# A change to a kernel

A Trainium2 kernel in Tile. Each change is traced through the code before it is run; then its result is given, and at the end why.

## The inputs

From the reference program:

~~~python
D_MODEL = 1024
BATCH = 1
SEQ = 1024
DEPTH = 1
RET_HEADS = 4
RET_DK = 256
RET_DV = 512
RET_CHUNK = 128
RET_QK_W = RET_HEADS * RET_DK
RET_V_W = RET_HEADS * RET_DV
ATT_GROUPS = ((128, 1), (512, 4), (2048, 16))
N_ATT_GROUPS = len(ATT_GROUPS)
ATT_HEADS_PER_GROUP = 4
ATT_HEAD_DIM = 128
ATT_GROUP_W = ATT_HEADS_PER_GROUP * ATT_HEAD_DIM
N_ATT_HEADS = N_ATT_GROUPS * ATT_HEADS_PER_GROUP
REL_BUCKETS = 32
REL_MAX_DIST = 2048
D_FF = 4 * D_MODEL
N_BRANCHES = 2
RMS_EPS = 1e-6
GN_EPS = 1e-5
ROPE_BASE = 10000.0
IN_SIZES = ([RET_QK_W, RET_QK_W, RET_V_W, RET_V_W]
            + [ATT_GROUP_W] * (3 * N_ATT_GROUPS)
            + [D_MODEL] * N_BRANCHES)
IN_COLS = sum(IN_SIZES)
IN_OFFSETS = [sum(IN_SIZES[:i + 1]) for i in range(len(IN_SIZES) - 1)]
kernel_name = "hybrid_retention_dilated_attn_block"
_drawn_inputs = setup_inputs
def setup_inputs(seed: int = 0) -> dict:
    key = jax.random.key(seed)
    ks = jax.random.split(key, 18)
    nrm = jax.random.normal
    f32 = jnp.float32
    return {
        "x": nrm(ks[0], (BATCH, SEQ, D_MODEL), f32),
        "c": nrm(ks[1], (BATCH, D_MODEL), f32),
        "w_ada": nrm(ks[2], (DEPTH, D_MODEL, 6 * D_MODEL), f32) * D_MODEL ** -0.5,
        "b_ada": nrm(ks[3], (DEPTH, 6 * D_MODEL), f32) * 0.02,
        "norm1_g": 1.0 + 0.02 * nrm(ks[4], (DEPTH, D_MODEL), f32),
        "w_in": nrm(ks[5], (DEPTH, D_MODEL, IN_COLS), f32) * D_MODEL ** -0.5,
        "rel_bias": nrm(ks[6], (REL_BUCKETS, N_ATT_HEADS), f32) * 0.5,
        "ret_gn_g": 1.0 + 0.02 * nrm(ks[7], (DEPTH, RET_V_W), f32),
        "ret_gn_b": 0.02 * nrm(ks[8], (DEPTH, RET_V_W), f32),
        "w_ret_out": nrm(ks[9], (DEPTH, RET_V_W, D_MODEL), f32) * RET_V_W ** -0.5,
        "w_att_out": nrm(ks[10], (DEPTH, ATT_GROUP_W, D_MODEL), f32) * ATT_GROUP_W ** -0.5,
        "w_o": nrm(ks[11], (DEPTH, D_MODEL, D_MODEL), f32) * D_MODEL ** -0.5,
        "norm2_g": 1.0 + 0.02 * nrm(ks[12], (DEPTH, D_MODEL), f32),
        "w_ff1": nrm(ks[13], (DEPTH, D_MODEL, D_FF), f32) * D_MODEL ** -0.5,
        "w_ff2": nrm(ks[14], (DEPTH, D_FF, D_MODEL), f32) * D_FF ** -0.5,
        "norm_f_g": 1.0 + 0.02 * nrm(ks[15], (D_MODEL,), f32),
    }
def setup_inputs(seed=0):
    import zlib
    import numpy as np
    out = dict(_drawn_inputs(seed))
    spreads = {}
    factors = {'norm1_g': 5.291,
     'ret_gn_g': 21.418,
     'ret_gn_b': 21.525,
     'norm2_g': 13.749,
     'norm_f_g': 21.063,
     'rel_bias': 14.762}
    for name, (base, spread) in spreads.items():
        noise = np.random.default_rng([zlib.crc32(name.encode()), seed]).standard_normal(out[name].shape)
        drawn = base * np.exp(spread * noise) if base else spread * noise
        out[name] = __import__('jax').numpy.asarray(drawn.astype(out[name].dtype))
    for name, factor in factors.items():
        out[name] = (out[name] * factor).astype(out[name].dtype)
    return out
~~~

## The kernel

This version passes the check below. Parts that the changes do not touch are left out, as marked.

~~~python
import math
from contextlib import ExitStack
import numpy as np
import concourse.bass as bass
import concourse.tile as tile
from concourse import mybir
from concourse._compat import with_exitstack
F32 = mybir.dt.float32
F32R = mybir.dt.float32r
AF = mybir.ActivationFunctionType
ALU = mybir.AluOpType
AX = mybir.AxisListType
P = 128
D = 1024
S = 1024
NK = D // P
H = 4
C = 128
NC = S // C
DV = 512
DFF = 4096
# ... lines 22 to 31 left out
CS_ONE = 140
CS_MH = 141
CS_W = 149
VC_N1 = 0
VC_N2 = 8
VC_NF = 16
VC_BADA = 24
VC_GNG = 72
VC_GNB = 88
VC_W = 104
class Steps:
# ... lines 43 to 48 stand in the diff
        nc = self.nc
        flat = [ld for loads, _, _ in self.steps for ld in loads]
        raws = {}
        state = {"issued": 0, "used": 0, "hold": len(flat)}
        def issue(hold=None):
            state["hold"] = hold or state["hold"]
            while state["issued"] < min(state["hold"], state["used"] + self.depth):
                i = state["issued"]
                raw = self.pool.tile([P, 1024], F32, tag="raw", name=f"raw{i}")
                src = flat[i][0]
                nc.sync.dma_start(raw if len(src.shape) == 2 else raw.rearrange("p (a b) -> p a b", a=src.shape[1]), src)
                raws[i] = raw
                state["issued"] += 1
        results = [[] for _ in self.steps]
        def weights_of(s):
            return sum(getattr(p, "weight", False) for _, p in self.steps[s][0])
        def prepare(s, room, only=False):
            if s >= len(self.steps):
                return
            loads = self.steps[s][0]
            while len(results[s]) < len(loads):
                prep = loads[len(results[s])][1]
                if getattr(prep, "weight", False):
                    if room == 0:
                        return
# ... lines 74 to 83 stand in the diff
            args = [r for r in results[s] if r is not None]
            if manual:
                body(lambda room=3 - mine: prepare(s + 1, room), *args)
            else:
                room = 3 - max(mine, 1)
                for t in (s + 1, s + 2):
                    if t < len(self.steps) and room > 0:
                        done = sum(getattr(p, "weight", False) for _, p in self.steps[t][0][:len(results[t])])
                        prepare(t, room - done, t == s + 2)
                        room -= weights_of(t)
                        if len(results[t]) < len(self.steps[t][0]):
                            break
                body(*args)
@with_exitstack
def block_kernel(ctx, tc, io, stop=None, dbg=None):
    nc = tc.nc
    ctx.enter_context(tc.manual_schedule())
    def fv(t):
        return t.bitcast(F32)
    dram = ctx.enter_context(tc.tile_pool(name="dram", bufs=1, space=bass.MemoryType.DRAM))
    cst = ctx.enter_context(tc.tile_pool(name="cst", bufs=1))
    wraw = ctx.enter_context(tc.tile_pool(name="wraw", bufs=3))
    whl = ctx.enter_context(tc.tile_pool(name="whl", bufs=3))
    psum = ctx.enter_context(tc.tile_pool(name="psum", bufs=2, space=bass.MemoryType.PSUM))
    def ps_mm(name):
        return psum.tile([P, 2, 512], F32, tag="mm", bufs=2, name=name)
    def ps_s(name, shape=(P, 512)):
        return psum.tile(list(shape), F32, tag="s", bufs=4, name=name)
    vec = cst.tile([P, VC_W], F32, name="vec")
    ct = cst.tile([P, CS_W], F32, name="ct")
# ... lines 114 to 119 stand in the diff
    SH1, SC1, G1, SH2, SC2, G2 = (8 * i for i in range(6))
    steps = Steps(nc, wraw, 3)
    def split_w(raw):
        hi = whl.tile([P, 1024], F32R, tag="wh", name=raw.name + "h")
        lo = whl.tile([P, 1024], F32R, tag="wl", name=raw.name + "l")
        nc.scalar.copy(hi, raw)
# ... lines 126 to 139 stand in the diff
    right0 = r0.enter_context(tc.tile_pool(name="right0", bufs=1, side="right"))
    cb = right0.tile([P, 1024], F32, name="cb")
    hpool_ctx = ExitStack()
    hpool = hpool_ctx.enter_context(tc.tile_pool(name="hpool", bufs=1))
    hh = [hpool.tile([P, S], F32R, name=f"hh{k}") for k in range(NK)]
    hl = [hpool.tile([P, S], F32R, name=f"hl{k}") for k in range(NK)]
    def halves(h, l):
        return [(h[:, :512], l[:, :512]), (h[:, 512:], l[:, 512:])]
    hx = [halves(hh[k], hl[k]) for k in range(NK)]
    decay = right0.tile([P, H * C], F32, name="decay")
    cs = right0.tile([P, 2, S], F32, name="cossin")
    st_ctx = ExitStack()
    spool = st_ctx.enter_context(tc.tile_pool(name="spool", bufs=1))
    xt = [spool.tile([P, S], F32, name=f"xt{k}") for k in range(NK)]
    rb1 = spool.tile([P, S], F32, name="rb1")
    bias_d = [[dram.tile([P, 384], F32, name=f"biasd{g}_{a}") for a in range(4)] for g in range(3)]
    early = []
    def early_mod():
        i = len(early)
        if i < 16:
            t = spool.tile([P, 1024], F32, tag="em", bufs=9, name=f"em{i}")
            nc.sync.dma_start(t, io["w_ada"][(SC1, SH1)[i % 2] + i // 2])
            early.append(t)
    def rstd_rows(acc, name, pool):
        nb = acc.shape[1] // P
        ss = ps_s(name + "ss")
        for b in range(nb):
            nc.tensor.matmul(ss[:, b:b + 1], acc[:, b * P:(b + 1) * P], ones, start=True, stop=True)
        rs = pool.tile([P, 8], F32, tag="rs", bufs=2, name=name + "rs")
        nc.vector.tensor_scalar(rs[:, :nb], ss[:, :nb], 1.0 / D, RMS_EPS, op0=ALU.mult, op1=ALU.add)
        nc.gpsimd.tensor_tensor(rs[:, :nb], rs[:, :nb], mhalf[:, :nb], op=ALU.pow)
        return rs
    def rstd_bcast(rs, b0, nb, name):
        rb = ps_s(name + "rb")
        for b in range(nb):
            nc.tensor.matmul(rb[:, b * P:(b + 1) * P], rs[:, b0 + b:b0 + b + 1].to_broadcast([P, P]),
                             ident, start=True, stop=True)
        return rb[:, :nb * P]
    bs1 = spool.tile([P, NK], F32, name="bs1")
    rel = spool.tile([P, 12], F32, name="rel")
    onehot = spool.tile([P, 3 * 384], F32, name="onehot")
    rows = spool.tile([P, 12, 384], F32, name="rows")
    crow = spool.tile([P, S], F32, tag="sq", bufs=2, name="crow")[:1]
# ... lines 183 to 190 stand in the diff
        nc.gpsimd.memset(onehot, 0.0)
        nc.sync.dma_start(crow, io["c"])
        nc.sync.dma_start(rel[:32], io["rel_bias"])
        for k in range(NK):
            nc.sync.dma_start(xt[k], io["xT"][k])
            if k == 2:
                nc.sync.dma_start(onehot[:33], io["onehot"])
        nc.sync.dma_start(ct, io["cst"])
        issue(1)
        early_mod()
        early_mod()
        nc.sync.dma_start(vec, io["vec"])
        issue(2)
        early_mod()
        early_mod()
        issue(3)
        for _ in range(5):
            early_mod()
        pc = ps_mm("pc")
# ... lines 210 to 226 left out
        rs = [rstd_rows(acc1[:, j * 512:(j + 1) * 512], f"n1{j}", spool) for j in range(2)]
# ... lines 228 to 242 left out
        first[i] = ps_s(f"pb{i}")
# ... lines 244 to 263 left out
    def mod_prep(i):
        def prep(raw):
            nc.vector.scalar_tensor_tensor(raw, raw, 1.0, cb, op0=ALU.mult, op1=ALU.mult,
                                           accum_out=mods[:, i:i + 1])
            nc.vector.tensor_add(mods[:, i:i + 1], mods[:, i:i + 1], vec[:, VC_BADA + i:VC_BADA + i + 1])
# ... lines 269 to 271 left out
    def h1_scale(k):
        sh = mods[:, SH1 + k:SH1 + k + 1]
# ... lines 274 to 282 left out
    def proj_mm(ps, w, ks=range(NK)):
        outs = ps if isinstance(ps, list) else [ps[:, 0, :], ps[:, 1, :]]
# ... lines 285 to 291 left out
        for i, _ in enumerate(gen):
# ... lines 293 to 296 left out
        for _ in gen:
# ... lines 298 to 300 left out
        for i, _ in enumerate(main):
# ... lines 302 to 307 left out
    R = {}
    def open_ret():
        st_ctx.close()
        R["p"] = ret_ctx.enter_context(tc.tile_pool(name="ret", bufs=1, reuse_waits="tile"))
        R["state"] = R["p"].tile([P, 2, DV], F32, name="state")
        R["sh"] = R["p"].tile([P, 2, DV], F32R, name="stateh")
# ... lines 314 to 323 left out
    def flat(ps):
        return ps.rearrange("p a b -> p (a b)")
    def rot1(h, i, ps, t=slice(0, S)):
# ... lines 327 to 330 left out
    def rot2(h, i, ps):
        qk = hd["qk"]
        t3, t4 = vtile(f"t3_{h}{i}"), vtile(f"t4_{h}{i}")
# ... lines 334 to 338 left out
        hi, lo = etile(raw.name + "vh", F32R), etile(raw.name + "vl", F32R)
# ... lines 340 to 342 left out
    def jit_qk(h, c):
        p = R["p"]
        src = hd["qk"][:, :, c * C:(c + 1) * C]
# ... lines 346 to 349 left out
    def s_kt(h, c):
        p = R["p"]
        t = hd["j", c]
        ps = ps_s(f"sT{h}{c}")
        for i in range(2):
            nc.tensor.matmul(ps[:, :2 * C], t[:, 0, 2 + i, :], t[:, :, i, :], start=i == 0, stop=False,
                             skip_group_check=True)
            nc.tensor.matmul(ps[:, :C], t[:, 1, 2 + i, :], t[:, 0, i, :], start=False, stop=i == 1,
                             skip_group_check=True)
# ... lines 359 to 378 left out
    def v_mm(ps, wv, c):
        tok = slice(c * C, (c + 1) * C)
        for k in range(NK):
            w = wv[k // 2]
            ws = slice((k % 2) * 512, (k % 2) * 512 + 512)
# ... lines 384 to 403 left out
        hd["on"] = [etile(f"on{h}{e}") for e in range(4)]
    def on_T(h, c):
        po = ps_s(f"oT{h}{c}", (P, 4, P))
        on = hd["o", c]
# ... lines 408 to 411 left out
    def u_final(h):
        for e in range(4):
            i = h * 4 + e
            t = hd["on"][e]
            nc.scalar.activation(t, t, AF.Identity, scale=vec[:, VC_GNG + i:VC_GNG + i + 1],
                                 bias=vec[:, VC_GNB + i:VC_GNB + i + 1])
            (nc.gpsimd if e % 2 == 0 else nc.vector).tensor_mul(t, t, hd["srg"][e])
            nc.sync.dma_start(u_d[i], t)
    def chunk(h, c, ahead, w=None):
# ... lines 421 to 426 left out
        ks = range(4 * (c % 2), 4 * (c % 2) + 4)
        vh, vl = hd["v"][c]
        st, sh, sl = R["state"], R["sh"], R["sl"]
# ... lines 430 to 469 left out
        on = p.tile([P, DV], F32, tag="on", bufs=1, name=f"onm{h}{c}")
# ... lines 471 to 477 left out
    def wsplit(ap):
        return ap, split_w
# ... lines 480 to 523 left out
        hi = whl.tile([P, 1024], F32R, tag="wh", name=raw.name + "h")
        lo = whl.tile([P, 1024], F32R, tag="wl", name=raw.name + "l")
        nc.scalar.copy(hi, raw)
        first["w"] = hi, lo
        first["low"] = lambda: nc.vector.tensor_sub(lo, raw, fv(hi))
# ... lines 529 to 535 left out
        for j, ps in enumerate(first["ps"][2]):
# ... lines 537 to 540 left out
        def body(w):
            ps = ps_mm(f"qkp{h}{which}{i}")
            if which == 0 and i == 0:
                proj_mm(ps, w, range(0, 4))
                on_T(h - 1, NC - 1)
                proj_mm(ps, w, range(4, 8))
                u_final(h - 1)
                new_head(h)
            else:
                proj_mm(ps, w)
            (rot1, rot2)[i](h, which, ps)
# ... lines 552 to 555 left out
        def body(*ws):
            v_proj(h, ws)
# ... lines 558 to 560 left out
        def body(*ws):
            for c in range(NC):
                ps = ps_s(f"av{g}{c}")
                v_mm(ps, ws, c)
                if c % 2 == 0:
                    t = vtile(f"av{g}{c}")
                o = t[:, DV * (c % 2):DV * (c % 2) + DV]
                nc.scalar.copy(o, ps)
                nc.sync.dma_start(va_d[g][c * C:(c + 1) * C], o)
# ... lines 570 to 584 left out
    A = {}
    att_ctx = ExitStack()
    right_ctx = ExitStack()
    def open_att():
        ret_ctx.close()
        r0.close()
        A["r1"] = right_ctx.enter_context(tc.tile_pool(name="right1", bufs=1, side="right", reuse_waits="tile"))
        A["p"] = att_ctx.enter_context(tc.tile_pool(name="att", bufs=1, reuse_waits="tile"))
# ... lines 593 to 626 left out
    def bias_load(pair):
        bt = A["p"].tile([P, 1280], F32, tag="bias", name=f"bias{pair}")
        A["bias"] = bt
        for g in range(3):
            for a in range(2):
                src = bias_d[g][2 * pair + a]
                if g < 2:
                    dst = bt[:, 512 * g + 256 * a:512 * g + 256 * a + 256]
                    off, w = 127, 256
                else:
                    dst = bt[:, 1024 + 128 * a:1024 + 128 * a + 128]
# ... lines 638 to 646 left out
    def att_q(pair, g, a, w, ps, is_q):
        t = "q" if is_q else "k"
        hi, lo = ring(f"{t}h{pair}{g}{a}"), ring(f"{t}l{pair}{g}{a}")
        src, h_, l_ = by_blocks(ps, g), shaped(hi, g), shaped(lo, g)
# ... lines 651 to 656 left out
        A[t, g, a] = (hi, lo)
# ... lines 658 to 662 left out
        for bank in SB[g]:
# ... lines 664 to 715 left out
    def v_prep(pair, g, j):
        def prep(raw):
            if g == 0:
                hi, lo = (A["r1"].tile([P, S], F32R, tag="att", bufs=8, name=f"{n}{pair}{g}{j}") for n in ("vh", "vl"))
            else:
                hi, lo = ring(f"vh{pair}{g}{j}"), ring(f"vl{pair}{g}{j}")
            nc.scalar.copy(hi, raw)
            nc.vector.tensor_sub(lo, raw, fv(hi))
            A["v", g, j] = (hi, lo)
# ... lines 725 to 781 left out
    PT = {
# ... lines 783 to 790 left out
        for i, (q, half, k) in enumerate(bank):
# ... lines 792 to 798 left out
    def pv_mm(g, a, bank, pt, acc, seen):
        ph, pl = pt
        runs = []
        for i, (q, half, k) in enumerate(bank):
# ... lines 803 to 806 left out
        for i, q, k, n in runs:
# ... lines 808 to 811 left out
            first = bk not in seen
# ... lines 813 to 827 left out
            ah = A["r1"].tile([P, S], F32R, tag="att", bufs=8, name=f"ah{h}")
            al = A["r1"].tile([P, S], F32R, tag="att", bufs=8, name=f"al{h}")
# ... lines 830 to 832 left out
    def pv(pair, *groups):
        items = [(g, a, bank) for g in groups for a in range(2) for bank in PT[g]]
# ... lines 835 to 855 left out
    def weave_pv(main, n, pair, *groups):
        parts, waits = sum(4 * len(PT[g]) for g in groups), 2 * len(groups) + 1
# ... lines 858 to 867 left out
    def att_step(pair, i, is_q):
        g, a = combos[i]
        def body(*args):
# ... lines 871 to 883 left out
            elif i > 0 and is_q:
                last = combos[i - 1]
# ... lines 886 to 898 left out
    def cover_step(pair, n):
        i = 4 * pair + n
        def body(w):
            ps = ps_mm(f"gate0{i}")
            gen = proj_gen(ps, w)
            if n == 0:
                weave(gen, 6, scores_gen(pair, *combos[-1]), len(SB[2]), lag=2, rest=False)
                drain(gen)
                scores_end(pair, *combos[-1])
                stats_out(pair, 2)
            elif n == 1:
                drain(at(gen, 5, lambda: weights(pair)))
            elif n == 2:
                for a in range(2):
                    pscale(0, a)
                for j in range(4):
                    gen = at(gen, 3 + j, (lambda j: lambda: pscale(1 + j // 2, j % 2))(j))
                drain(gen)
            else:
                weave_pv(gen, NK - 1, pair, 0)
            if n == 3:
                t = A["r1"].tile([P, S], F32, tag="att", bufs=8, name=f"g0{i}s")
            else:
                t = ring(f"g0{i}s", F32)
            nc.scalar.activation(t, flat(ps), AF.Sigmoid)
            nc.sync.dma_start(gate_d[i], t)
# ... lines 925 to 927 left out
    for pair in range(2):
        for i, (g, a) in enumerate(combos):
            for is_q, src in ((True, io["w_aq"]), (False, io["w_ak"])):
                more = v_loads(0, 1 if is_q else 2) if i == 0 and pair == 1 else []
                steps.add(att_step(pair, i, is_q), [wsplit(src[g * 4 + 2 * pair + a])] + more,
                          manual=i == 0 and pair == 1)
        for n in range(4):
            steps.add(cover_step(pair, n), [wsplit(io["w_gate"][4 * pair + n])] + (v_loads(pair, 0) if n == 3 else []))
    G = {}
    gate_ctx = ExitStack()
    mh_ctx = ExitStack()
    def gate_step(b, i):
        def body(*args):
            w = args[-1]
            ps = ps_mm(f"gate{b}{i}")
            if i == 0:
                weave_pv(at(proj_gen(ps, w), 5, args[0]), NK - 1, 1, 1, 2)
                att_ctx.close()
                G["p"] = gate_ctx.enter_context(
                    tc.tile_pool(name="gates", bufs=1, side="right", reuse_waits="tile"))
            else:
                proj_mm(ps, w)
            t = G["p"].tile([P, S], F32, tag=f"g{b}", bufs=8, name=f"g{b}{i}")
            nc.scalar.activation(t, flat(ps), AF.Sigmoid)
            G[b, i] = t
            for j in {0: (), 7: (6, 7)}.get(i, (i - 1,)):
                G[0, j] = G["p"].tile([P, S], F32, tag="g0", bufs=8, name=f"g0{j}")
                nc.sync.dma_start(G[0, j], gate_d[j])
            if i == 7:
                open_mh()
        return body
    for i in range(8):
        steps.add(gate_step(1, i), [wsplit(io["w_gate"][8 + i])] + (v_loads(1, 1) + v_loads(1, 2) if i == 0 else []),
                  manual=i == 0)
    def open_mh():
        hpool_ctx.close()
        G["mh"] = mh_ctx.enter_context(tc.tile_pool(name="mh", bufs=1, reuse_waits="tile"))
# ... lines 965 to 970 stand in the diff
        def prep(raw):
            if h % 2 == 0:
                r = []
                for j in range(2):
                    s = raw[:, 512 * j:512 * j + 512]
                    hi, lo = mh(f"uh{h}{e}{j}"), mh(f"ul{h}{e}{j}")
                    nc.scalar.copy(hi, s)
                    nc.vector.tensor_sub(lo, s, fv(hi))
                    r.append((hi, lo))
            else:
                hi = A["r1"].tile([P, S], F32R, tag="att", bufs=8, name=f"uh{h}{e}")
                lo = A["r1"].tile([P, S], F32R, tag="att", bufs=8, name=f"ul{h}{e}")
                nc.scalar.copy(hi, raw)
                nc.vector.tensor_sub(lo, raw, fv(hi))
                r = halves(hi, lo)
            G["u", h, e] = r
        return prep
    def k4_mm(ps, w, f, xs):
        for k in range(4):
            mm3([ps[:, 0, :], ps[:, 1, :]], wk(w, 4 * f + k), xs[k], k == 0, k == 3)
    def att_out_step(j):
        def body(w):
            xs = [halves(*A["att", h]) for h in range(4)]
            for f in range(2):
                ps = ps_mm(f"ao{j}{f}")
                k4_mm(ps, w, f, xs)
                m = G[1, 2 * j + f]
                nc.vector.tensor_mul(m, m, flat(ps))
        return body
    def ret_out_step(h, j):
        def body(w):
            xs = [G["u", h, e] for e in range(4)]
            for f in range(2):
                i = 2 * j + f
                ps = ps_mm(f"ro{h}{j}{f}")
                k4_mm(ps, w, f, xs)
                m, sg = G[1, i], G[0, i]
                t = G["mp"].tile([P, S], F32, tag="rl", bufs=2, name=f"rt{h}{i}")
                nc.vector.tensor_mul(t, flat(ps), sg)
                (nc.vector if h == H - 1 else nc.gpsimd).tensor_add(m, m, t)
                if h == H - 1:
                    r = []
                    for hf in range(2):
                        s = m[:, 512 * hf:512 * hf + 512]
                        hi, lo = mh(f"mh{i}{hf}"), mh(f"ml{i}{hf}")
                        nc.scalar.copy(hi, s)
                        nc.vector.tensor_sub(lo, s, fv(hi))
                        r.append((hi, lo))
                    G["m", i] = r
            if h == H - 1 and j > 0:
                x1_load(2 * j - 2)
                x1_load(2 * j - 1)
        return body
    behind = []
    for j in range(4):
        steps.add(att_out_step(j), [wsplit(io["w_att_out"][j])] + behind)
        behind = [(u_d[j], u_prep(0, j))]
    for h in range(H):
# ... lines 1029 to 1037 stand in the diff
        if f == 0:
            acc = pool.tile([P, 512], F32, tag="nacc", bufs=2, name=f"acc{key}")[:, :n]
            nc.scalar.activation(acc, x, AF.Square)
            G["acc", key] = acc
        else:
            sq = pool.tile([P, 512], F32, tag="nsq", bufs=2, name=f"sq{key}{f}")[:, :n]
            nc.scalar.activation(sq, x, AF.Square)
            (nc.vector if f == 7 else nc.gpsimd).tensor_add(G["acc", key], G["acc", key], sq)
    def wo_step(hf, f):
        def body(w):
# ... lines 1048 to 1053 stand in the diff
                mm3([ps], wk(w, k), [G["m", k][hf]], k == 0, k == NK - 1)
            if hf == 1 and f == 2:
                G["rs"] = rstd_rows(G["acc", "n20"], "n20", G["mp"])
            if hf == 1 and f == 3:
# ... lines 1058 to 1131 stand in the diff
            for f in range(2):
                i = 2 * j + f
                ps = ps_mm(f"f2{c}{i}")
                k4_mm(ps, w, f, xs)
                x = G["x1", i]
                nc.vector.scalar_tensor_tensor(x, flat(ps), mods[:, G2 + i:G2 + i + 1], x, op0=ALU.mult, op1=ALU.add)
        return body
    RUNS = ((0, 512), (512, 256), (768, 256))
    WL = {}
    def last_prep(j):
        def prep(raw):
            for f in range(2):
                src = raw[:, 512 * f:512 * f + 512]
                hi, lo = mh(f"wlh{j}{f}"), mh(f"wll{j}{f}")
                nc.scalar.copy(hi, src)
                nc.vector.tensor_sub(lo, src, fv(hi))
                WL[2 * j + f] = (hi, lo)
        return prep
    def ff2_last(r, j):
        t0, n = RUNS[r]
        hs = slice(t0, t0 + n)
        def body():
# ... lines 1154 to 1178 left out
    def fin_rows(r):
        G["rs", r] = rstd_rows(G["acc", f"nf{r}"], f"nf{r}", G["mp"])
    def fin_bcast(r):
        G["rb", r] = rstd_bcast(G["rs", r], 0, RUNS[r][1] // P, f"nf{r}")
    def fin_out(r, tiles):
        t0, n = RUNS[r]
        hs = slice(t0, t0 + n)
        for i in tiles:
            if i % 2 == 0:
                G["fo", r] = staging(r, i)
            o = G["fo", r]
            nc.vector.scalar_tensor_tensor(o[:, i % 2, :], G["x1", i][:, hs], vec[:, VC_NF + i:VC_NF + i + 1],
                                           G["rb", r], op0=ALU.mult, op1=ALU.mult)
            if i % 2 == 1:
                nc.sync.dma_start(io["out"][i - 1:i + 1].rearrange("f p t -> p f t")[:, :, hs], o)
    def staging(r, i):
        n = RUNS[r][1]
        if n == 512:
            t = G["mp"].tile([P, 1024], F32, tag="rl", bufs=2, name=f"out{r}{i}")
        else:
# ... lines 1199 to 1218 stand in the diff
    right_ctx.close()
# ... lines 1220 to 1225 stand in the diff
    return np.ascontiguousarray(t).reshape(k // 512 * 4, P, 1024)
def _vcols(w, width):
    n = w.shape[1] // width
    kk = 1024 // width
    t = w.reshape(NK // kk, kk, P, n, width).transpose(3, 0, 2, 1, 4)
    return np.ascontiguousarray(t).reshape(n * (NK // kk), P, 1024)
def _vec(v):
    return np.asarray(v).reshape(-1, P).T
def _constants():
    f = np.float32
    half = 128
    inv = (f(10000.0) ** (-np.arange(half, dtype=f) / f(half))).astype(f)
    ang = inv[:, None] * np.arange(S, dtype=f)[None, :]
    cossin = np.stack([np.cos(ang), np.sin(ang)], axis=1).astype(f)
    cst = np.zeros((P, CS_W), f)
    decay = np.zeros((P, H * C), f)
    cst[:, CS_ID:CS_ID + P] = np.eye(P, dtype=f)
    i = np.arange(C, dtype=np.float64)
# ... lines 1244 to 1266 left out
def pack(x, c, w_ada, b_ada, norm1_g, w_in, rel_bias, ret_gn_g, ret_gn_b,
         w_ret_out, w_att_out, w_o, norm2_g, w_ff1, w_ff2, norm_f_g):
    A = np.asarray
    w = A(w_in)[0]
    att = w[:, 6144:10752].reshape(1024, 3, 3, 512)
    a = {
        "xT": np.ascontiguousarray(A(x)[0].T).reshape(NK, P, S),
        "c": A(c).reshape(1, D),
        "w_ada": np.ascontiguousarray(A(w_ada)[0].T).reshape(48, P, D),
        "vec": np.ascontiguousarray(np.concatenate(
            [_vec(A(norm1_g)[0]), _vec(A(norm2_g)[0]), _vec(A(norm_f_g)), _vec(A(b_ada)[0]),
             _vec(A(ret_gn_g)[0]), _vec(A(ret_gn_b)[0])], axis=1)),
        "rel_bias": A(rel_bias),
        "w_rq": _cols(w[:, 0:1024]),
        "w_rk": _cols(w[:, 1024:2048]),
        "w_rv": _vcols(w[:, 2048:4096], 512),
        "w_rg": _cols(w[:, 4096:6144]),
        "w_aq": _cols(att[:, :, 0].reshape(1024, 1536)),
        "w_ak": _cols(att[:, :, 1].reshape(1024, 1536)),
        "w_av": _vcols(att[:, :, 2].reshape(1024, 1536), 512),
        "w_gate": _cols(w[:, 10752:12800]),
# ... lines 1288 to 1294 stand in the diff
    return a
def kernel(**inputs):
    import concourse.bacc as _bacc
    from concourse.bass_utils import run_bass_kernel_spmd as _run
    packed = pack(**inputs)
    nc = _bacc.Bacc("TRN2", target_bir_lowering=False, num_devices=1, dynamic_dma_scratch_size=1024)
    arrays, io = {}, {}
    for name, a in packed.items():
        arrays[f"in_{name}_dram"] = a
        io[name] = nc.dram_tensor(f"in_{name}_dram", a.shape, mybir.dt.from_np(a.dtype), kind="ExternalInput").ap()
    io["out"] = nc.dram_tensor("out_0_dram", (NK, P, S), F32, kind="ExternalOutput").ap()
    with tile.TileContext(nc) as tc:
        block_kernel(tc, io)
    r = _run(nc, [arrays], core_ids=[0])
    out = r.results[0]["out_0_dram"].reshape(D, S)
    return np.ascontiguousarray(out.T).reshape(1, S, D)
~~~

## The check

Each version is built for the chip and then run in the instruction-level simulator with its race detector on. The run must end, and the outputs must be finite and agree with the reference within bounds. A version can fail by a data race, a semaphore race, a deadlock, NaN or inf, wrong values, a read of memory that it has not written, or a refusal by the build. The simulator fills memory that was never written with NaN and refuses most reads of bytes that still belong to an earlier tile. Tile gives a tile its slot at its first write; tiles of one tag take their slots in the order in which the code first writes them, while other ready work may be reordered; a deadlock over slots is found when the kernel is built.

## Change 1, to the kernel above

~~~diff
--- before.py
+++ after.py
@@ -43,6 +43,9 @@
     def __init__(self, nc, pool, depth):
         self.nc, self.pool, self.depth = nc, pool, depth
         self.steps = []
+        self.gate = None
+    def mark(self):
+        self.gate = sum(len(loads) for loads, _, _ in self.steps)
     def add(self, body, loads=(), manual=False):
         self.steps.append((list(loads), body, manual))
     def run(self, pre):
@@ -74,10 +77,12 @@
                     room -= 1
                 elif only:
                     return
+                if state["used"] not in raws:
+                    return
                 results[s].append(prep(raws.pop(state["used"])))
                 state["used"] += 1
                 issue()
-        pre(issue, lambda room: prepare(0, room), len(flat))
+        pre(issue, lambda room: prepare(0, room), self.gate, len(flat))
         for s, (loads, body, manual) in enumerate(self.steps):
             prepare(s, len(loads))
             mine = weights_of(s)
@@ -114,6 +119,7 @@
     mods = cst.tile([P, 48], F32, name="mods")
     a1 = cst.tile([P, NK], F32, name="a1")
     a2 = cst.tile([P, NK], F32, name="a2")
+    dsh = cst.tile([P, NK // 2], F32, name="dsh")
     ident = ct[:, CS_ID:CS_ID + P]
     ones = ct[:, CS_ONE:CS_ONE + 1]
     mhalf = ct[:, CS_MH:CS_MH + 8]
@@ -126,14 +132,14 @@
         nc.vector.tensor_sub(lo, raw, fv(hi))
         return hi, lo
     split_w.weight = True
-    def mm3(outs, w, xs, first, last):
+    def mm3(outs, w, xs, first, last, skip=False):
         wh, wl = w
         for o, (xh, xl) in zip(outs, xs):
-            nc.tensor.matmul(o, wl, xh, start=first, stop=False)
+            nc.tensor.matmul(o, wl, xh, start=first, stop=False, skip_group_check=skip)
         for o, (xh, xl) in zip(outs, xs):
-            nc.tensor.matmul(o, wh, xl, start=False, stop=False)
+            nc.tensor.matmul(o, wh, xl, start=False, stop=False, skip_group_check=skip)
         for o, (xh, xl) in zip(outs, xs):
-            nc.tensor.matmul(o, wh, xh, start=False, stop=last)
+            nc.tensor.matmul(o, wh, xh, start=False, stop=last, skip_group_check=skip)
     def wk(w, k):
         return w[0][:, k * P:(k + 1) * P], w[1][:, k * P:(k + 1) * P]
     r0 = ExitStack()
@@ -183,8 +189,9 @@
     orow = spool.tile([P, S], F32, tag="sq", bufs=2, name="orow")[:1, :P]
     acc1 = spool.tile([P, S], F32, name="acc1")
     first = {}
-    def startup(issue, prepare, n_loads):
-        first["release"] = lambda: issue(n_loads)
+    def startup(issue, prepare, n_gate, n_loads):
+        first["release"] = lambda: issue(n_gate)
+        first["release all"] = lambda: issue(n_loads)
         nc.vector.memset(rel, 0.0)
         nc.vector.memset(rel[32:33], 1.0)
         nc.vector.memset(orow, 1.0)
@@ -965,6 +972,8 @@
         nc.vector.scalar_tensor_tensor(a2, mods[:, SC2:SC2 + NK], 1.0, vec[:, VC_N2:VC_N2 + NK],
                                        op0=ALU.add, op1=ALU.mult)
         G["mp"] = mh_ctx.enter_context(tc.tile_pool(name="mp", bufs=1, reuse_waits="tile"))
+        sh = mods[:, SH2:SH2 + NK].rearrange("p (m j) -> p m j", j=2)
+        nc.vector.tensor_sub(dsh, sh[:, :, 0], sh[:, :, 1])
     def mh(name):
         return G["mh"].tile([P, 512], F32R, tag="mh", bufs=32, name=name)
     def u_prep(h, e):
@@ -1029,9 +1038,9 @@
         for j in range(4):
             steps.add(ret_out_step(h, j), [wsplit(io["w_ret_out"][4 * h + j])] + behind)
             behind = [(u_d[4 * (h + 1) + j], u_prep(h + 1, j))] if h + 1 < H else []
-    def x1_load(f):
-        t = G["p"].tile([P, S], F32, tag="g0", bufs=8, name=f"x1_{f}")
-        nc.sync.dma_start(t, io["xT"][f])
+    def x1_load(f, src=None):
+        t = G["p"].tile([P, S], F32, tag="g0", bufs=8, name=f"x1{'r' if src else ''}_{f}")
+        nc.sync.dma_start(t, (src or io["xT"])[f])
         G["x1", f] = t
     def norm_acc(x, f, key, pool):
         n = x.shape[1]
@@ -1048,6 +1057,15 @@
             if hf == 0 and f == 0:
                 x1_load(6)
                 x1_load(7)
+            if (hf, f) == (1, 4):
+                for q, part in ((0, 1), (1, 1), (0, 2), (1, 2)):
+                    w1_load(q, part)
+            if (hf, f) == (1, 5):
+                w1_load(2, 1)
+            if (hf, f) == (1, 6):
+                wprep((0, "11"), (0, "12"))
+            if (hf, f) == (1, 7):
+                wprep((1, "11"), (1, "12"), (0, "s1"), (1, "s1"))
             hs = slice(512 * hf, 512 * hf + 512)
             ps = ps_s(f"wo{hf}{f}")
             for k in range(NK):
@@ -1058,74 +1076,229 @@
                 G["rb"] = rstd_bcast(G["rs"], 0, 4, "n20")
             x = G["x1", f][:, hs]
             nc.vector.scalar_tensor_tensor(x, ps, mods[:, G1 + f:G1 + f + 1], x, op0=ALU.mult, op1=ALU.add)
+            nc.sync.dma_start(x1_d[f][:, hs], x)
             norm_acc(x, f, f"n2{hf}", G["mp"])
             if hf == 1 and f >= 3:
-                h2_tiles(0, ((0, 1), (2, 3), (4, 5), (6,), (7,))[f - 3])
+                h2_first(((0, 1), (2, 3), (4, 5), (6,), (7,))[f - 3])
         return body
-    def h2_tiles(hf, ks):
-        hs = slice(512 * hf, 512 * hf + 512)
+    x1_d = [dram.tile([P, S], F32, name=f"x1d{f}") for f in range(8)]
+    X = {}
+    def h2_first(ks):
         def low():
-            k, t, hi, lo = G.pop("h2low")
+            k, t, lo, hi = G.pop("h2low")
             nc.vector.scalar_tensor_tensor(lo, t, mods[:, SH2 + k:SH2 + k + 1], fv(hi), op0=ALU.add, op1=ALU.subtract)
         for k in ks:
-            t = G["mp"].tile([P, 512], F32, tag="h2t", bufs=2, name=f"h2t{hf}{k}")
-            nc.vector.scalar_tensor_tensor(t, G["x1", k][:, hs], a2[:, k:k + 1], G["rb"], op0=ALU.mult, op1=ALU.mult)
-            hi, lo = mh(f"h2h{hf}{k}"), mh(f"h2l{hf}{k}")
+            t = G["x1", k][:, :512]
+            nc.vector.scalar_tensor_tensor(t, t, a2[:, k:k + 1], G["rb"], op0=ALU.mult, op1=ALU.mult)
+            hi, lo = mh(f"h2h{k}"), mh(f"h2l{k}")
             nc.scalar.activation(hi, t, AF.Identity, bias=mods[:, SH2 + k:SH2 + k + 1])
-            G["h2", hf, k] = (hi, lo)
+            X[("11", "21")[k % 2], k // 2] = (hi, lo)
             if "h2low" in G:
                 low()
-            G["h2low"] = (k, t, hi, lo)
+            G["h2low"] = (k, t, lo, hi)
         if ks[-1] == NK - 1:
             low()
     for hf in range(2):
         for f in range(8):
             steps.add(wo_step(hf, f), [wsplit(io["w_o"][f])])
-    M = {}
-    def relu2(ps, dst, name):
-        n = dst[0].shape[1]
-        r = G["mp"].tile([P, 1024], F32, tag="rl", bufs=2, name=name)
-        v = r[:, :n]
-        nc.scalar.activation(v, ps, AF.Relu)
-        nc.gpsimd.tensor_mul(v, v, v)
-        nc.scalar.copy(dst[0], v)
-        nc.vector.tensor_sub(dst[1], v, fv(dst[0]))
-    def a_tile(t):
-        pool, tag = ((A["r1"], "att"), (G["p"], "g1"))[t % 2]
-        hi = pool.tile([P, S], F32R, tag=tag, bufs=8, name=f"a{t}h")
-        lo = pool.tile([P, S], F32R, tag=tag, bufs=8, name=f"a{t}l")
-        M["a", t] = (hi, lo)
-        return hi, lo
-    def ff1_half(t, hf, w):
-        ps = ps_s(f"f1{t}{hf}")
+    steps.mark()
+    M, W1 = {}, {}
+    NQ = DFF // 256
+    ORDER = ("11", "s1", "s3", "s2", "12", "22", "s4")
+    OPERAND = {"11": "11", "12": "21", "s1": "t1", "s2": "t2", "s3": "t3", "22": "t4", "s4": "22"}
+    BANK = {"11": 0, "12": 0, "s1": 1, "s4": 1, "s2": 2, "s3": 3, "22": 3}
+    a_d = [dram.tile([P, S], F32, name=f"ad{t}") for t in range(2 * NQ)]
+    wslots = ["att"] * 4 + ["wh", "wl"] * 3
+    def w1_load(q, part):
+        if q < 2 and part == 2:
+            t = G["p"].tile([P, 1024], F32, tag="g1", bufs=8, name=f"w1r{q}{part}")
+        elif q < 3:
+            t = wraw.tile([P, 1024], F32, tag="raw", name=f"w1r{q}{part}")
+        else:
+            t = G["p"].tile([P, 1024], F32, tag="g0", bufs=8, name=f"w1r{q}{part}")
+        nc.sync.dma_start(t, io["w_ff1"][2 * q + part - 1])
+        W1[q, part] = t
+    def wprep(*items):
+        for q, n in items:
+            b11, b12 = W1[q, 1][:, :512], W1[q, 1][:, 512:]
+            b21, b22 = W1[q, 2][:, :512], W1[q, 2][:, 512:]
+            if n in ("s1", "s2", "s3", "s4"):
+                if n == "s1":
+                    W1[q, "sum"] = G["mp"].tile([P, 2, 512], F32, tag="rl", bufs=2, name=f"ws{q}")
+                src = W1[q, "sum"][:, int(n == "s3")]
+                x, y = {"s1": (b21, b22), "s2": (src, b11), "s3": (b21, b11), "s4": (src, b12)}[n]
+                nc.vector.tensor_add(src, x, y)
+            else:
+                src = {"11": b11, "12": b12, "22": b22}[n]
+            tag = wslots.pop(0)
+            if tag == "att":
+                t = A["r1"].tile([P, 1024], F32R, tag="att", bufs=8, name=f"wc{q}{n}")
+            else:
+                t = whl.tile([P, 1024], F32R, tag=tag, name=f"wc{q}{n}")
+            nc.scalar.copy(t[:, :512], src)
+            nc.vector.tensor_sub(t[:, 512:], src, fv(t[:, :512]))
+            W1[q, n] = t, tag
+    def product(q, n, ms=range(4)):
+        bank = BANK[n]
+        if bank == 0 and n == "11" and ms[0] == 0:
+            ps = ps_mm(f"f1{q}")
+            M["ps", q] = [ps[:, 0], ps[:, 1], None, None]
+        if M["ps", q][bank] is None:
+            M["ps", q][bank] = ps_s(f"f1{q}{bank}")
+        t, tag = W1[q, n]
+        o = M["ps", q][bank]
+        for m in ms:
+            mm3([o], (t[:, m * P:m * P + P], t[:, 512 + m * P:512 + m * P + P]), [X[OPERAND[n], m]],
+                m == 0 and n not in ("12", "s4", "22"), m == 3, True)
+        if ms[-1] == 3:
+            wslots.append(tag)
+    def relu2(q, n, src):
+        if ("out", q) not in M:
+            M["out", q] = [G["p"].tile([P, S], F32, tag="g0", bufs=8, name=f"a{2 * q + i}") for i in range(2)]
+        i, t = int(n[0]) - 1, int(n[1]) - 1
+        o = M["out", q][i][:, 512 * t:512 * t + 512]
+        if len(src) == 1:
+            nc.scalar.activation(o, src[0], AF.Relu)
+        else:
+            (nc.vector.tensor_add if n == "12" else nc.vector.tensor_sub)(o, *src)
+            nc.scalar.activation(o, o, AF.Relu)
+        nc.scalar.activation(o, o, AF.Square)
+        if n in ("12", "21"):
+            nc.sync.dma_start(a_d[2 * q + i], M["out", q][i])
+    def post(q, n):
+        a, d, b, c = M["ps", q]
+        if n == "11":
+            M["u", q] = G["mp"].tile([P, 512], F32, tag="nsq", bufs=2, name=f"u{q}")
+            nc.scalar.copy(M["u", q], a)
+        elif n == "s2":
+            M["v", q] = G["mp"].tile([P, 512], F32, tag="h2t", bufs=2, name=f"v{q}")
+            nc.vector.tensor_sub(M["u", q], M["u", q], b)
+            nc.vector.tensor_sub(M["v", q], c, M["u", q])
+            relu2(q, "22", (M["v", q], d))
+        elif n == "12":
+            relu2(q, "11", (a,))
+        elif n == "22":
+            relu2(q, "21", (c, M["u", q]))
+        elif n == "s4":
+            relu2(q, "12", (M["u", q], d))
+    def x_split(name, m, src, pool, tag, bufs, k=None):
+        if tag == "mh":
+            hi, lo = mh(f"x{name}{m}h"), mh(f"x{name}{m}l")
+        else:
+            t = pool.tile([P, 1024], F32R, tag=tag, bufs=bufs, name=f"x{name}{m}")
+            hi, lo = t[:, :512], t[:, 512:]
+        X[name, m] = hi, lo
+        if k is None:
+            nc.scalar.copy(hi, src)
+            return lambda: nc.vector.tensor_sub(lo, src, fv(hi))
+        sh = mods[:, SH2 + k:SH2 + k + 1]
+        nc.scalar.activation(hi, src, AF.Identity, bias=sh)
+        return lambda: nc.vector.scalar_tensor_tensor(lo, src, sh, fv(hi), op0=ALU.add, op1=ALU.subtract)
+    def ff1(ahead):
+        def t_(k, half):
+            return G["x1", k][:, 512 * half:512 * half + 512]
+        def norm(k):
+            t = t_(k, 1)
+            nc.vector.scalar_tensor_tensor(t, t, a2[:, k:k + 1], G["rb"], op0=ALU.mult, op1=ALU.mult)
+        product(0, "11")
+        G["rs"] = rstd_rows(G["acc", "n21"], "n21", G["mp"])
+        post(0, "11")
+        wprep((0, "s3"), (1, "s3"))
+        product(1, "11")
+        post(1, "11")
+        product(0, "12", range(0, 1))
+        G["rb"] = rstd_bcast(G["rs"], 0, 4, "n21")
+        product(0, "12", range(1, 4))
+        product(1, "12")
+        wprep((0, "22"), (1, "22"))
+        low = None
+        for m in range(4):
+            norm(2 * m)
+            t1 = t_(2 * m, 0)
+            nc.vector.tensor_sub(t1, t1, t_(2 * m, 1))
+            if low:
+                low()
+            low = x_split("t1", m, t1, None, "mh", 32)
+        norm(1)
+        low()
+        product(0, "s1")
+        product(1, "s1")
+        lows = []
+        for m in range(4):
+            if m > 0:
+                norm(2 * m + 1)
+            lows.append(x_split("22", m, t_(2 * m + 1, 1), None, "mh", 32, 2 * m + 1))
+            t3 = t_(2 * m, 1)
+            nc.vector.scalar_tensor_tensor(t3, t3, dsh[:, m:m + 1], t_(2 * m + 1, 1), op0=ALU.add, op1=ALU.subtract)
+            if m > 0:
+                low()
+            low = x_split("t3", m, t3, G["p"], "g1", 8)
+        wprep((0, "s2"))
+        low()
+        product(0, "s3")
+        product(1, "s3")
+        for l in lows:
+            l()
+        wprep((1, "s2"))
+        for m in range(4):
+            k = 2 * m + 1
+            t2 = t_(k, 1)
+            nc.vector.scalar_tensor_tensor(t2, t2, mods[:, SH2 + k:SH2 + k + 1], t_(2 * m, 0), op0=ALU.add, op1=ALU.add)
+            if m > 0:
+                low()
+            low = x_split("t2", m, t2, G["p"], "g1", 8)
+        wprep((0, "s4"))
+        low()
+        product(0, "s2")
+        product(1, "s2")
+        w1_load(2, 2)
+        wprep((1, "s4"))
+        for m in range(4):
+            k = 2 * m + 1
+            t4 = t_(k, 0)
+            nc.vector.scalar_tensor_tensor(t4, t4, mods[:, SH2 + k:SH2 + k + 1], t_(k, 1), op0=ALU.add, op1=ALU.subtract)
+            if m > 0:
+                low()
+            low = x_split("t4", m, t4, A["r1"], "att", 8)
+        low()
         for k in range(NK):
-            mm3([ps], wk(w, k), [G["h2", hf, k]], k == 0, k == NK - 1)
-        hs = slice(512 * hf, 512 * hf + 512)
-        hi, lo = M["a", t]
-        relu2(ps, (hi[:, hs], lo[:, hs]), f"rl{t}{hf}")
-    def ff1_first(ahead, *ws):
-        for t in range(3):
-            a_tile(t)
-            ps = ps_s(f"f1{t}0")
-            for k in range(NK):
-                mm3([ps], wk(ws[t], k), [G["h2", 0, k]], k == 0, k == NK - 1)
-                if t == 0 and k == 4:
-                    G["rs"] = rstd_rows(G["acc", "n21"], "n21", G["mp"])
-                if t == 1 and k == 1:
-                    G["rb"] = rstd_bcast(G["rs"], 0, 4, "n21")
-                    h2_tiles(1, range(8))
-            relu2(ps, [x[:, :512] for x in M["a", t]], f"rl{t}0")
-        for t in range(3):
-            ff1_half(t, 1, ws[t])
-            if t == 0:
-                ahead(1)
-    def ff1(t):
-        def body(w):
-            ps = ps_mm(f"f1{t}")
-            for k in range(NK):
-                mm3([ps[:, 0, :], ps[:, 1, :]], wk(w, k), [G["h2", 0, k], G["h2", 1, k]], k == 0, k == NK - 1)
-            relu2(flat(ps), a_tile(t), f"rl{t}")
-        return body
+            del G["x1", k]
+        for q in (3, 4):
+            for part in (1, 2):
+                w1_load(q, part)
+        for q in range(2):
+            post(q, "s2")
+        for q in range(2):
+            post(q, "12")
+        sums = [(q, n) for q in range(2, NQ) for n in ORDER]
+        items = [(q, n) for n in ("s4", "22") for q in range(2)] + sums
+        for i, (q, n) in enumerate(items):
+            if q > 2 and n == ORDER[0] and q + 2 < NQ:
+                for part in (1, 2):
+                    w1_load(q + 2, part)
+            if q == NQ - 1:
+                if n == "11":
+                    first["release all"]()
+                if n in ("s2", "12"):
+                    for f in range(3):
+                        x1_load(f + 3 * (n == "12"), x1_d)
+            product(q, n)
+            while sums and len(wslots) > 1:
+                wprep(sums.pop(0))
+            post(q, n)
+            if q == NQ - 1 and n == "12":
+                ahead()
+        x1_load(6, x1_d)
+        x1_load(7, x1_d)
+    def a_prep(t):
+        def prep(raw):
+            pool, tag = ((G["p"], "g1"), (A["r1"], "att"))[t // 4 % 2]
+            hi = pool.tile([P, S], F32R, tag=tag, bufs=8, name=f"a{t}h")
+            lo = pool.tile([P, S], F32R, tag=tag, bufs=8, name=f"a{t}l")
+            nc.scalar.copy(hi, raw)
+            nc.vector.tensor_sub(lo, raw, fv(hi))
+            M["a", t] = (hi, lo)
+        return prep
     def ff2(c, j):
         def body(w):
             xs = [halves(*M["a", 4 * c + k]) for k in range(4)]
@@ -1199,20 +1372,16 @@
             t = G["mh"].tile([P, 512], F32, tag="mh", bufs=32, name=f"out{r}{i}")
         return t.rearrange("p (f t) -> p f t", f=2)
     nff = DFF // P
-    steps.add(ff1_first, [wsplit(io["w_ff1"][t]) for t in range(3)], manual=True)
-    steps.add(ff1(3), [wsplit(io["w_ff1"][3])])
+    steps.add(ff1, manual=True)
+    behind = [(a_d[t], a_prep(t)) for t in range(4)]
     for c in range(7):
-        seq = [(1, 4), (2, 0), (2, 1), (2, 2), (2, 3), (1, 5), (1, 6), (1, 7)]
-        if c == 6:
-            seq = [(1, 4), (2, 0), (2, 1), (1, 5), (1, 6), (1, 7), (2, 2), (2, 3)]
-        for kind, i in seq:
-            if kind == 1:
-                steps.add(ff1(4 * c + i), [wsplit(io["w_ff1"][4 * c + i])])
-            else:
-                steps.add(ff2(c, i), [wsplit(io["w_ff2"][4 * c + i])])
+        for j in range(4):
+            steps.add(ff2(c, j), behind + [wsplit(io["w_ff2"][4 * c + j])])
+            behind = [(a_d[4 * c + 4 + j], a_prep(4 * c + 4 + j))]
     for r in range(3):
         for j in range(4):
-            steps.add(ff2_last(r, j), [(io["w_ff2"][28 + j], last_prep(j))] if r == 0 else [])
+            steps.add(ff2_last(r, j), behind + [(io["w_ff2"][28 + j], last_prep(j))] if r == 0 else [])
+            behind = []
     steps.run(startup)
     mh_ctx.close()
     gate_ctx.close()
@@ -1220,6 +1389,10 @@
 def _cols(w):
     k, n = w.shape
     return np.ascontiguousarray(w.reshape(k // P, P, n // P, P).transpose(2, 1, 0, 3)).reshape(n // P, P, -1)
+def _pairs(w):
+    k, n = w.shape
+    t = w.reshape(k // 256, 2, P, n // 256, 2, P).transpose(3, 4, 2, 1, 0, 5)
+    return np.ascontiguousarray(t).reshape(n // P, P, -1)
 def _k4(w):
     k = w.shape[0]
     t = w.reshape(k // 512, 4, P, 4, 2, P).transpose(0, 3, 2, 4, 1, 5)
@@ -1288,7 +1461,7 @@
         "w_ret_out": _k4(A(w_ret_out)[0]),
         "w_att_out": _k4(A(w_att_out)[0]),
         "w_o": _cols(A(w_o)[0]),
-        "w_ff1": _cols(A(w_ff1)[0]),
+        "w_ff1": _pairs(A(w_ff1)[0]),
         "w_ff2": _k4(A(w_ff2)[0]),
     }
     a.update(_constants())
~~~

### Trace

1. The hunks, in order.
- `Steps` gains `gate`/`mark`. `prepare` returns early if the raw is not issued.
- `dsh` [P,4] is added in `cst`. `mm3` gains `skip`.
- `startup` takes `n_gate`. `open_mh` computes `dsh`.
- `x1_load` takes a source.
- `wo_step` issues `w1_load`/`wprep` and stores x1 to DRAM `x1_d`.
- `h2_first` works in place in the x1 tiles.
- `ff1` becomes seven block products per 256 output columns. It uses tags `att`, `wh`, `wl`, `raw`, `g0`, `g1`, `mh`, `rl`, `nsq`, `h2t`, `rs` and PSUM `mm`, `s`. It stores to `a_d`.
- `a_prep` reloads `a_d`. The step list and the `_pairs` packing change.

2. Packing. `_pairs` reshapes k as (m, j, p) and n as (q, i, c), then orders (q, i, p, j, m, c). Row 2q+i therefore has columns 512j+128m+c. `w1_load(q, part)` reads row 2q+part-1, so b11, b12, b21, b22 are (output i, contraction parity j). Column block m is k tile 2m+j, which matches `X[OPERAND[n], m]` built from tiles 2m and 2m+1.

3. Algebra. Let X11, X12 be even tiles and X21, X22 odd tiles, the second index being the token half. In code:
- t1=X11-X12, t3=X12-X22, t2=X22+X11-X12, t4=X21-t2.
- s1=b21+b22, s2=s1+b11, s3=b21+b11, s4=s2+b12.

With u=b11X11-s2t2:
- `v - d` is s3t3-u-s1t1. Its X11 coefficient is -b11+s2-s1=0. X12: s3+b... gives s3-s2+s1=b21+b22-b22=b21, and X22: -s3+s2=b22. This is output 22.
- u+s1t1+s4X22: X11 is b11-s2+s1=0, X12 is s2-s1=b11, X22 is -s2+s4=b12. This is output 12.
- s3t3+b22t4-u: X11 is -b22-b11+s2=b21, X21 is b22, X12 is s3+b22-s2=0, X22 is -s3-b22+s2=0. This is output 21.

The signs hold. The shift cancels in t1, `dsh` is even minus odd for t3, and the odd shift is added in t2 and t4.

4. Are the partial sums read at the right moment? Bank 0 takes 11 then 12, and `post(q,"11")` copies after 11. Bank 1 takes s1 then s4, and `post(q,"s2")` reads d before s4. Bank 3 takes s3 then 22, and v reads c before 22. For q=0,1 the printed order is 11, 12, s1, s3, s2, the s2 and 12 posts, then s4 and 22. `post(0,"11")` stands before `product(0,"12",...)`. The second product has `first` false; the Trainium skill's PSUM page says such a matmul adds where the bit is set, and a clear covers only its own 2 KiB bank. Each bank holds one group.

5. In-place operands. Could t2 overwrite a tile that the low half of X22 still needs? The `lows` list is drained by `for l in lows: l()` before the t2 loop. The t1 low is called before t3 alters anything, and the final `low()` follows the `h2_first` loop before t1 exists. `nc.sync.dma_start(x1_d[f][:, hs], x)` and `norm_acc` precede normalisation, so `x1_d` holds the residual.

6. Raw slots (3). By the body of wo(1,4), wo(1,6) is split and wo(1,7) is issued, the last before the gate. W1[0,1] and W1[1,1] take the other two slots. Before wo(1,5)'s body, wo(1,7) is split, freeing the slot for W1[2,1]. `w1_load(2, 2)` is a fourth: W1[0,1] is last read by (0,s4), prepared just before. Closed.

7. `g1` (8): w1r02, w1r12, four t3, four t2 make ten. The two weights are last read by "22", prepared before t1, so their slots are free for t2's third and fourth tiles. `mh`: 11, 21, t1, 22 use 8 each, 32 in all; the hf=1 halves have been consumed by then.

8. Weight slots. The initial ten are att×4, (wh, wl)×3.
- 11 and 12 for both q take att×4; s1, s3 and 22 take wh/wl pairs.
- The four att come back after 12; (0,s2), (1,s2), (0,s4) pop att.
- After s2 two return, and (1,s4) takes another att. At most four are live, plus four for t4: eight.

In the loop one entry is kept, so nine are outstanding. After item (q, s4) preparation reaches (q+2, s1). Is W1[q+2] loaded? The load sits at (q,"11") for q>2, and q=3,4 are preloaded. `rl` then holds sums q+1 and q+2; sum q ended with (q,s4). It fits two.

9. `g0` (8).
- The x1 tiles are all last read by t4's lows, traced before w3, w4 (four) and outputs 0, 1 (four) claim slots.
- Output 2 at (2,s2) follows the stores of 0 and 1.
- In the middle, at (8,"11"): w9, w10 and outputs 7, then 8 need eight at most, with 6 stored.
- Last: x1 0–2 at (15,s2), output 15 two, x1 3–5 make eight; x1 6,7 come after both stores of output 15.

No claim waits on a later release.

10. PSUM. `mm` has two: q=2 starts after `post(0,"s4")`. `s` has four: c and b for q=0,1; the n21 broadcast's last reader, norm(7), precedes s2. `u` in `nsq` (2): u0's last readers, the 22 and s4 posts, precede (2,"11").

11. Gate. After `mark`, the lookahead from wo(1,7) reaches ff2(0,0), whose first load is `a_prep`, not a weight, and `only` returns. At (15,"11") `release all` issues a_d[0..2], stored long before. `ahead()` at (15,"12") fills `g1` with a0..a3, eight tiles; t2 and t3 were last read by s2 and s3 of q=15. `split_w` needs one wh and one wl while at most two weights remain live. The last stores, a_d[30] and a_d[31], are traced before their loads at ff2(6,3) and ff2_last(0,0).

12. Later operands. ff2(c) needs a[4c..4c+3]: a7 arrives with ff2(1,0), and a31 with `ff2_last(0,0)` through `behind`. Preps return None and are filtered, so `body()` gets no argument. a8 reuses a `g1` slot after ff2(0,3).

13. Legality. Every two-tensor op has at most one PSUM input: `(u, b)`, `(c, u)`, `(v, d)`, `(u, d)`. No GpSimd op touches PSUM. Repeated tile names such as "f112" (q=1 bank 2, and q=12) have a counterpart in the removed `f1{t}{hf}` and `f1{t}`, which both gave "f111". When mods SH2 is written is in lines left out; `a2` already reads SC2 at the same place.

14. The riskiest access is the partial-sum read of d and c in `post(q,"s2")` before s4 and 22 add on. The `ORDER` tuple and the separate q=0,1 posts close it. Slot counts come out full but not over, the algebra is right, and the remaining doubt is rounding from the extra sums and unseen lines. The forecast is a pass.

Verdict before the run: it passes the check (chance of passing: 82 in 100).

### Result

The version passed the check. It also gave the right result on a Trainium2 chip.

## Why change 1 passed

A near version deadlocked:

~~~text
DeadlockException: Deadlock detected!
Tile f10_12124 (needed by I-12235, InstMatmult from kernel.py::138) is waiting for a slot of tag 'mm' of pool 'psum' (bufs=2); all of that tag's slots are held by f10_12123, f11_12155.
If the tiles on a line above must be live at the same time, raise bufs= for their tag or give some of them another tag.
  line 1475, in kernel: with tile.TileContext(nc) as tc:
~~~

From that version to this one:

~~~diff
--- before.py
+++ after.py
@@ -133,12 +133,12 @@
         return hi, lo
     split_w.weight = True
-    def mm3(outs, w, xs, first, last):
+    def mm3(outs, w, xs, first, last, skip=False):
         wh, wl = w
         for o, (xh, xl) in zip(outs, xs):
-            nc.tensor.matmul(o, wl, xh, start=first, stop=False)
+            nc.tensor.matmul(o, wl, xh, start=first, stop=False, skip_group_check=skip)
         for o, (xh, xl) in zip(outs, xs):
-            nc.tensor.matmul(o, wh, xl, start=False, stop=False)
+            nc.tensor.matmul(o, wh, xl, start=False, stop=False, skip_group_check=skip)
         for o, (xh, xl) in zip(outs, xs):
-            nc.tensor.matmul(o, wh, xh, start=False, stop=last)
+            nc.tensor.matmul(o, wh, xh, start=False, stop=last, skip_group_check=skip)
     def wk(w, k):
         return w[0][:, k * P:(k + 1) * P], w[1][:, k * P:(k + 1) * P]
@@ -1140,11 +1140,15 @@
             W1[q, n] = t, tag
     def product(q, n, ms=range(4)):
-        if ("ps", q) not in M:
-            M["ps", q] = [*(ps_mm(f"f1{q}")[:, i] for i in range(2)), ps_s(f"f1{q}b"), ps_s(f"f1{q}c")]
+        bank = BANK[n]
+        if bank == 0 and n == "11" and ms[0] == 0:
+            ps = ps_mm(f"f1{q}")
+            M["ps", q] = [ps[:, 0], ps[:, 1], None, None]
+        if M["ps", q][bank] is None:
+            M["ps", q][bank] = ps_s(f"f1{q}{bank}")
         t, tag = W1[q, n]
-        o = M["ps", q][BANK[n]]
+        o = M["ps", q][bank]
         for m in ms:
             mm3([o], (t[:, m * P:m * P + P], t[:, 512 + m * P:512 + m * P + P]), [X[OPERAND[n], m]],
-                m == 0 and n not in ("12", "s4", "22"), m == 3 and n not in ("11", "s1", "s3"))
+                m == 0 and n not in ("12", "s4", "22"), m == 3, True)
         if ms[-1] == 3:
             wslots.append(tag)
@@ -1199,13 +1203,13 @@
         product(0, "11")
         G["rs"] = rstd_rows(G["acc", "n21"], "n21", G["mp"])
+        post(0, "11")
         wprep((0, "s3"), (1, "s3"))
         product(1, "11")
+        post(1, "11")
         product(0, "12", range(0, 1))
         G["rb"] = rstd_bcast(G["rs"], 0, 4, "n21")
         product(0, "12", range(1, 4))
         product(1, "12")
-        post(0, "11")
         wprep((0, "22"), (1, "22"))
-        post(1, "11")
         low = None
         for m in range(4):
~~~

The tightest place is PSUM tag `mm`, with `bufs=2`, because q=0 and q=1 are in flight together.

In the near version, `*(ps_mm(f"f1{q}")[:, i] for i in range(2))` calls `ps_mm` once per `i`, so each q gets two tiles, each only half used. A tile takes its slot at its first write. `product(0, "11")` and `product(1, "11")` therefore fill both slots with f10_12123 and f11_12155. The second q=0 tile, f10_12124, is first written by `product(0, "s1")`. The holders are last read by the `relu2(q, "11", (a,))` of `post(q, "12")`, which stands after `s1`. That gives the printed deadlock. The message names the tiles; that I-12235 belongs to `s1` is likely.

The passing code has `ps = ps_mm(f"f1{q}")` once, then `ps[:, 0], ps[:, 1]`: two tiles in all, released by `post(q, "s4")` before `(2, "11")`. The deciding rule, slots taken at first write, is Tile's, and the message shows it.

The near version would also have been wrong once built (not run). Its `post(0, "11")` followed `product(0, "12")`, so `u` would have copied the sum of both products. The passing order copies first.

The trace in hindsight. The forecast was right. Step 10 decided it: two `mm` slots, with q=2 starting after `post(0,"s4")`. It takes one `mm` tile per q without quoting `ps = ps_mm(f"f1{q}")`, the line that makes this so. Step 4 closed the other risk, the copy of product 11 before 12 is added.

Step 3's algebra holds: s3-s2 is -b22, so its "s3-s2+s1=b21+b22-b22" is right; only the fragment "s3+b..." before it is garbled.

Step 9 says that t4's lows are the last readers of all the x1 tiles. They read only the odd ones; the even tiles are last read earlier, by the t2 sums, so the slots are free all the same.

Step 13 leaves the writing of SH2 to left-out lines. The result settles that, and step 14's doubt about rounding from the extra sums.

To carry over. When a change keeps several PSUM accumulators open across two interleaved groups, count how often the allocator is called, a generator's calls included, and compare the tiles first written before any release with `bufs`.
